# A change to a kernel

A Trainium2 kernel in raw Bass for eight cores. Each change is traced through the code before it is run; then its result is given, and at the end why.

## The inputs

From the reference program:

~~~python
D_MODEL = 1024
BATCH = 8
SEQ = 4096
DEPTH = 1
DA_HEADS = 4
DA_V_DIM = D_MODEL // (2 * DA_HEADS)
DA_HEAD_DIM = DA_V_DIM // 2
A_QK = DA_HEADS * 2 * DA_HEAD_DIM
A_V = DA_HEADS * DA_V_DIM
Q_BLOCK = 128
GLA_HEADS = 4
GLA_DV = D_MODEL // (2 * GLA_HEADS)
GLA_DK = GLA_DV // 2
B_QK = GLA_HEADS * GLA_DK
B_V = GLA_HEADS * GLA_DV
GLA_GATE_RANK = 16
GLA_TAU = 16.0
GLA_CHUNK = 64
RMS_EPS = 1e-6
SPLITS = (A_QK, A_QK, A_V, A_V,
          B_QK, B_QK, B_V, B_V, GLA_GATE_RANK,
          D_MODEL, D_MODEL)
D_IN = sum(SPLITS)
kernel_name = 'hybrid_diffattn_gla_gated_merge'
def setup_inputs(seed: int = 0) -> dict:
    key = jax.random.key(seed)
    ks = jax.random.split(key, 16)
    L = DEPTH
    nrm = jax.random.normal
    f32 = jnp.float32
    return {
        'x': nrm(ks[0], (BATCH, SEQ, D_MODEL), f32),
        'g_pre': 1.0 + 0.05 * nrm(ks[1], (L, D_MODEL), f32),
        'w_in': nrm(ks[2], (L, D_MODEL, D_IN), f32) * D_MODEL ** -0.5,
        'lam_q1': 0.1 * nrm(ks[3], (L, DA_HEAD_DIM), f32),
        'lam_k1': 0.1 * nrm(ks[4], (L, DA_HEAD_DIM), f32),
        'lam_q2': 0.1 * nrm(ks[5], (L, DA_HEAD_DIM), f32),
        'lam_k2': 0.1 * nrm(ks[6], (L, DA_HEAD_DIM), f32),
        'g_sub_a': 1.0 + 0.05 * nrm(ks[7], (L, DA_V_DIM), f32),
        'w_alpha': nrm(ks[8], (L, GLA_GATE_RANK, B_QK), f32) * GLA_GATE_RANK ** -0.5,
        'b_alpha': 0.1 * nrm(ks[9], (L, B_QK), f32),
        'g_sub_b': 1.0 + 0.05 * nrm(ks[10], (L, GLA_DV), f32),
        'w_up_a': nrm(ks[11], (L, A_V, D_MODEL), f32) * A_V ** -0.5,
        'w_up_b': nrm(ks[12], (L, B_V, D_MODEL), f32) * B_V ** -0.5,
        'w_out': nrm(ks[13], (L, D_MODEL, D_MODEL), f32) * D_MODEL ** -0.5,
        'g_post': 1.0 + 0.05 * nrm(ks[14], (L, D_MODEL), f32),
    }
~~~

## The kernel

This version passes the check below. Parts that the changes do not touch are left out, as marked.

~~~python
import math
from contextlib import ExitStack
import numpy as np
import ml_dtypes
import concourse.bass as bass
import concourse.mybir as mybir
from concourse.bass_utils import run_bass_kernel_spmd
F32 = mybir.dt.float32
BF16 = mybir.dt.bfloat16
AF = mybir.ActivationFunctionType
ALU = mybir.AluOpType
AX = mybir.AxisListType
S = 4096
D = 1024
T = 512
NT = S // T
LAST = NT - 1
DIN = 5648
EPS = 1e-6
LAM_INIT = 0.8 - 0.6 * math.exp(-0.3 * 0)
SLOPES = [2.0 ** (-8.0 * (h + 1) / 4) for h in range(4)]
# ... lines 22 to 27 stand in the diff
for _nm, _col in (("QA", C_QA), ("KA", C_KA)):
    for _p in range(2):
        PIECES[f"{_nm}{_p}"] = ("fm", _col + 256 * _p)
# ... lines 31 to 41 left out
PID = {nm: i for i, nm in enumerate(PIECES)}
QKV = ["QA0", "QA1", "KA0", "KA1", "VA0", "VA1"]
# ... lines 44 to 47 left out
def loads():
    seq = [(nm, 1) for nm in QKV[4:6] + QKV[0:4]] + [(nm, 0) for nm in Z_PIECES + G_PIECES]
    for t in range(1, NT):
        seq += [(nm, t - 1) for nm in E_FIRST] + [(nm, t) for nm in Z_PIECES] + [(nm, t - 1) for nm in E_PIECES]
        seq += [(nm, t) for nm in G_PIECES]
        if t < LAST:
            seq += [(nm, t + 1) for nm in QKV]
    seq += [(nm, LAST) for nm in E_FIRST + ["GA1", "GB1", "U0", "GA2", "GB2", "U1", "GA3", "GB3", "U2", "U3"] + [f"WO{i}" for i in range(4)]]
    return seq
LOADS = loads()
# ... lines 58 to 63 stand in the diff
    return {"QA": ("q", t, 2 * p + 1), "KA": ("k", t, 2 * p + 1), "VA": ("v", t, 3), "ZA": ("za", t, 3), "VB": ("vb", t, 3),
            "ZB": ("zb", t, 3), "QB": ("qkb", t, 2 * p + 1), "GA": ("ga", t, 2 * p + 1), "GB": ("gb", t, 2 * p + 1),
            "U": ("ub", t, 2 * p + 1), "WO": ("wo", t, 3, 1)}[nm[:-1]]
def convs_of(i):
    order = sorted(FIRST.values())
    n = 0
    for j in order:
        per = 2 if PIECES[LOADS[j][0]][0] == "fm" else 1
        if j == i:
            return [list(range(n + per * q, n + per * q + per)) for q in range(4)]
# ... lines 74 to 85 left out
MODEL_ENGINES = ("pe", "act", "dve", "pool", "sp")
LATENCY = {"pe": 0.144, "act": 0.025, "dve": 0.025, "pool": 0.07, "sp": 0.04}
# ... lines 88 to 97 left out
class ModelEngine:
    def __init__(self, model, name):
# ... lines 100 to 103 left out
        self.last = None
# ... lines 105 to 107 left out
    def wait_ge(self, *event):
        self.settle()
        self.need = max(self.need, self.model.time_of(event))
    def on(self, part, *event):
        part.need = max(part.need, self.model.time_of(event))
        return part
    def part(self, time):
        self.settle()
        self.last = Part(time, self.need)
        self.need = 0.0
        return self.last
    def settle(self):
        p = self.last
        if p is None:
            return
        self.last = None
        start = max(self.now, p.need + LATENCY[self.name])
        end = start + p.time
        self.now = end - 0.06
        if self.name == "pe":
            self.now, end = end, end + 0.166
        elif self.name == "sp":
            self.now = start + 0.43
            self.model.dma = max(self.model.dma, start + 1.0) + p.time
            end = self.model.dma + 0.9
        self.since = start
        for e in p.events:
            self.model.when[e] = end
    def matmul(self, out, lhsT, rhs, start, stop, skip_group_check=False):
        tiles = (128 // lhsT.shape[0]) * (128 // out.shape[0])
        switch = 0.095 if (tiles > 1) != self.tiled else 0.0
        self.tiled = tiles > 1
        return self.part(out.free_size() / 2400.0 / tiles + 0.0025 + switch)
    def transpose(self, out, in_, identity):
        return self.matmul(out, in_, identity, True, True)
    def activation(self, out, in_, func, scale=1.0, bias=0.0, accum_out=None):
# ... lines 144 to 147 left out
        return self.part(0.065 + 0.00104 * out.free_size() + load + staged + (0.09 if accum_out is not None else 0.0))
# ... lines 149 to 172 left out
    def dma_start(self, out, in_):
        return self.part(min(out.nbytes(), in_.nbytes()) / 250000.0)
class Model:
# ... lines 176 to 182 left out
    def inc(self, part, sem, *events, by=1):
        part.events += events
    def time_of(self, event):
        return self.when.get(event, 0.0)
# ... lines 187 to 193 left out
    def late(self, events):
        events = [e for n in events for e in ([n] if isinstance(n, tuple) else n())]
        return max([self.when.get(e, self.now("pe") + 50.0) + LATENCY["pe"] - self.now("pe") for e in events] + [0.0])
# ... lines 197 to 203 stand in the diff
    chains = []
    def chain_off(key, *steps):
        chains.append([key, list(steps), None])
    def advance(c):
        _, _, fn = c[1].pop(0)
        c[2] = None
        if not c[1]:
            chains.remove(c)
        fn()
    def is_due(c):
        e, needs, _ = c[1][0]
# ... lines 215 to 221 left out
        if c[2] is None:
            c[2] = t
        return now(e) <= t + SLACK or t > c[2] + PATIENCE
    def run_due():
        again = True
        while again:
            again = False
            for c in list(chains):
                if c in chains and is_due(c):
# ... lines 231 to 240 stand in the diff
                while len(c[1]) > left:
                    advance(c)
    idle = ["f0", "f1", "q0", "q1", "q2"]
# ... lines 244 to 248 left out
    def take():
        b = min(idle, key=bank_time)
        idle.remove(b)
        uses[b] += 1
        return b, uses[b] - 1
    def give(bn):
        idle.append(bn[0])
# ... lines 256 to 259 left out
    xs = {"loaded": 0, "limit": 1, "extra": False}
# ... lines 261 to 270 left out
    def x_load(done=None):
        if done is not None:
            del x_owner[done]
        while xs["loaded"] < min(len(XROWS), xs["limit"]):
            i = xs["loaded"]
            k = x_free(i)
            if k is None:
# ... lines 278 to 280 left out
            put("x_load", i, k, x_before.get(k))
            x_before[k] = i
            xs["loaded"] += 1
            g = XROWS[i]
            if XROWS.index(g) == i:
# ... lines 286 to 295 left out
    def x_take(g, again=False):
        i = XROWS.index(g)
        if again:
            i = XROWS.index(g, i + 1)
        assert i < xs["loaded"]
        return i
# ... lines 302 to 308 stand in the diff
    def stage_piece(i):
        nm = LOADS[i][0]
        parts = []
        for part in range(4):
            n = count["stage"]
            count["stage"] += 1
            put("stage_load", i, part, n)
            for half in range(2 if PIECES[nm][0] == "fm" else 1):
                parts.append(("conv", i, part, half, n))
# ... lines 318 to 324 stand in the diff
    def flush(keep):
        while len(pend) > keep:
            for p in pend.pop(0)[1]:
                run_part(p)
    def store(slot):
        put("w_store", owed.pop(slot)[1])
    def convert():
        while pend and mode["ahead"]:
            p = pend[0][1][0]
# ... lines 334 to 338 left out
            run_part(pend[0][1].pop(0))
            if not pend[0][1]:
                pend.pop(0)
    def tick():
        convert()
        if mode["calm"]:
            for slot in list(owed):
                owed[slot][0] += 1
                if owed[slot][0] > 3:
# ... lines 348 to 367 stand in the diff
        return i
    def weights_in(names):
        def events():
            i = ring["used"]
            res = []
            for j in range(i, i + len(names)):
                res += [("conv", c) for q in convs_of(j) for c in q] if FIRST[LOADS[j][0]] == j else [("w_load", j)]
# ... lines 375 to 382 stand in the diff
            def f():
                if lo == 0:
                    st["b"] = take()
                group(lo, hi, *st["b"])
                if hi == n:
# ... lines 388 to 397 left out
    def before(units, fn, *more):
        c, f0, needs, banks = units[0]
        return [(c, lambda: (fn(), f0()), [*needs, *more], banks)] + units[1:]
# ... lines 401 to 404 left out
    def rows_in(t):
        return [("hT", 4 * t + s) for s in range(4)]
    def fm_chain(key, t, jj, load_of, evict):
        return chain(8, lambda lo, hi, *b: put("fm", key, t, jj, load_of(), lo, hi, *b), evict, rows_in(t))
    def fm_piece(kind, t, nm, p, ev):
        st = {}
        units = []
        for jj in range(2):
            j = 2 * p + jj
            units += fm_chain((kind, t, j), t, jj, lambda: st["i"], lambda *b, j=j: put(ev, t, j, *b))
        return then(before(units, lambda: st.update(i=acquire(nm)), weights_in([nm])), release)
    def tm_row(kind, t, s, loads_of, ev):
        return chain(8, lambda lo, hi, *b: put("tm", (kind, t, s), t, s, *loads_of(), lo, hi, *b), lambda *b: put(ev, t, s, *b), [("hT", 4 * t + s)])
    def tm_chunk(kind, t, names, ev):
# ... lines 419 to 422 left out
        return then(before(units, lambda: st.update(i=[acquire(n) for n in names]), weights_in(names)), lambda: release(2))
# ... lines 424 to 435 left out
        put("a_tr", 4 * t + s, *once())
    def rows_done(t):
# ... lines 438 to 444 stand in the diff
    def bstep(c, needs, *args):
        return (c, lambda: put(*args, *once()), needs, 1)
    def u_glaproj(t):
        u_lr = chain(8, lambda lo, hi, *b: put("lr", t, lo, hi, *b), lambda *b: put("lr_out", t, *b), rows_in(t), cost=0.08)
# ... lines 449 to 451 left out
        alpha = before(alpha, lambda: finish("fin", t - 1, 1), *stored(1))
# ... lines 453 to 461 left out
        qku = fm_piece("qkb", t, "QB0", 0, "qkb_out") + fm_piece("qkb", t, "QB1", 1, "qkb_out")
        return u_lr, vbu[0:2] + alpha + vbu[2:] + zbu + before(qku, lambda: finish("decay", t), ("eblast", t))
    def core_units(t, k, scrap):
# ... lines 465 to 472 left out
        for s in range(4):
            core += [bstep(0.45 * k, [("khT", t, 1)], "g_at", t, s)]
            core += before([bstep(0.46 * k, [("ATs", t, s), ] + ([("stbf", t if s else t - 1, (s - 1) % 4)] if t + s else [])
# ... lines 476 to 482 left out
    def u_e(t):
        last = t == LAST
        order = []
        for p in range(4):
            st = {}
            gates = []
            own = last and p % 2 == 0
            for j in range(2):
                jj = 2 * p + j
                for nm in ("a", "b"):
                    u = fm_chain(("g" + nm, t, jj), t, j, lambda st=st, nm=nm: st[nm],
                                 lambda *b, nm=nm, jj=jj, own=own: put("gate_out", t, nm, jj, own, *b))
                    if j == 0:
                        u = before(u, lambda st=st, nm=nm, p=p: st.update({nm: acquire(f"G{nm.upper()}{p}")}), weights_in([nm]))
# ... lines 497 to 499 left out
            for j in range(2):
                jj = 2 * p + j
                for nm in ("a", "b"):
                    u = chain(4, lambda lo, hi, *b, st=st, nm=nm, jj=jj: put("up", nm, t, jj, st["u"], *b),
                              lambda *b, nm=nm, jj=jj, own=own: put("up_out", nm, t, jj, own, *b),
                              [("gaT", t, k) for k in range(4)] if nm == "a" else [("gbT", t, 3)])
                    if j == 0 and nm == "a":
                        u = before(u, lambda st=st, p=p: (heads_done(t), st.update(u=acquire(f"U{p}"))), weights_in("U"))
                    if nm == "b":
                        u = before(u, lambda: finish("ew", t, 3))
# ... lines 510 to 585 left out
    def pass_time(wait):
        first = None
        for c in chains:
            e, needs, _ = c[1][0]
            if all(n in model.when for n in needs):
                at = max([model.when[n] for n in needs] + [0.0])
                at = max(at + LATENCY["pe"], now("pe") + bank_late(1)) if e == "pe" else max(at, now(e))
                if first is None or at < first[0]:
                    first = (at, c)
        if pend and mode["ahead"]:
            p = pend[0][1][0]
            at = max(model.time_of(("staged", p[4])), now(conv_by(count["conv"]))) if p[0] == "conv" else 0.0
            if first is None or at < first[0]:
                first = (at, None)
        if first is None or first[0] >= now("pe") + wait:
            return False
        if first[1] is not None:
            advance(first[1])
        else:
            run_part(pend[0][1].pop(0))
            if not pend[0][1]:
                pend.pop(0)
        return True
    def run_stage(attend, segments):
        length = [sum(u[0] for u in attend) + 0.1, sum(u[0] for m, s in segments for u in m + s)]
        done = [0.0, 0.0]
        for main, side in segments:
            parts = [sum(u[0] for u in main), sum(u[0] for u in side)]
            gone = [0.0, 0.0]
            while main or side:
                ahead = done[1] / length[1] - done[0] / length[0]
                far = [gone[0] / max(parts[0], 0.1), 0.6 * gone[1] / max(parts[1], 0.1)]
                choice = [(max(-ahead, 0.0) * DRIFT, 0, attend)] if attend else []
                for k, units in ((0, main), (1, side)):
                    if units:
                        choice.append((max(ahead, 0.0) * DRIFT + max(far[k] - far[1 - k], 0.0) * SIDE if main and side else max(ahead, 0.0) * DRIFT,
                                       k + 1, units))
                def waits(c):
# ... lines 624 to 627 left out
                    if u[3] == 4 and all(units[0][3] for units in (main, side) if units):
                        first = now("pe") + wait + 0.45
                        wait += max(min(bank_late(5) + now("pe"), max(first, now("act")) + 0.75) - first - 0.2, 0.0)
# ... lines 631 to 647 left out
    def get(*names):
        for nm in names:
            st[nm] = acquire(nm)
    def pro_fm(kind, t, nm):
# ... lines 652 to 656 left out
        return units if t else before(units, lambda: get(nm), weights_in([nm]))
    def pro_qkv(t):
        rows = [tm_row("v", t, s, lambda: (st["VA0"], st["VA1"]), "v_out") for s in range(4)]
        q = pro_fm("q", t, "QA0") + pro_fm("q", t, "QA1")
        k = pro_fm("k", t, "KA0") + pro_fm("k", t, "KA1")
        if t == 0:
            rows[0] = before(rows[0], lambda: get("VA0", "VA1"), weights_in(["VA0", "VA1"]))
            return sum(rows, []) + q + k
        return then(sum(rows, []), lambda: release(2)) + then(q, lambda: release(2)) + then(k, lambda: release(2))
    mode["ahead"] = True
# ... lines 667 to 669 left out
    w_next()
    w_next()
    x_limit(4)
# ... lines 673 to 684 stand in the diff
    last_e = u_e(LAST)
    for t in range(NT):
# ... lines 687 to 695 stand in the diff
                def products(p):
                    sums = [("free", 1, 4 * p[0] + p[1] - 1)] if p[2] == 0 and p[0] + p[1] > 0 else []
                    sums += [("sz", "za", 0, 3)] if p[0] == 0 and p[1] > 1 else []
                    return 0.45, lambda: pv(*p), sums + [("P", *p, m) for m in range(2)], 0
                if prev:
                    attend.append(products(prev[0]))
                attend.append((0.85, lambda h=h, kb=kb: scores(t, h, kb), [("KT", kb // 4, h), ("QT", t, h)], 4))
                if prev:
                    attend[-1:] = then(attend[-1:], products(prev[1])[1])
                prev = [(t, h, kb), (t, h, kb + 1)]
        run_stage(attend, stage_units(t))
        if t == 0:
            put("constants", 2)
            x_limit(len(XROWS))
    pv(*prev[0])
    pv(*prev[1])
    mode["tail"] = True
    run_units(last_e[0][4:] + last_e[1] + u_f(LAST))
    for s in range(4):
# ... lines 715 to 721 stand in the diff
    def __init__(self, known):
        self.known = known
        self.value = {}
        self.count = {}
        self.sems = {}
    def inc(self, ins, sem, *events, by=1):
        ins.then_inc(self.sems[sem], by)
        self.count[sem] = self.count.get(sem, 0) + by
        for e in events:
            assert e not in self.value, e
            self.value[e] = (sem, self.count[sem])
# ... lines 733 to 736 left out
class Queue:
    def __init__(self, engine, counts):
        self.engine = engine
        self.counts = counts
        self.held = {}
    def wait_ge(self, *event):
        sem, value = self.counts.at(event)
        if self.held.get(sem, 0) < value:
            self.engine.wait_ge(self.counts.sems[sem], value)
            self.held[sem] = value
    def on(self, ins, *event):
        sem, value = self.counts.at(event)
        if self.held.get(sem, 0) < value:
            ins._wait_ge(self.counts.sems[sem], value)
            self.held[sem] = value
        return ins
def _build(known=None):
    nc = bass.Bass("TRN2", target_bir_lowering=False)
    def din(name, shape, dt=F32):
        return nc.dram_tensor(name, shape, dt, kind="ExternalInput").ap()
# ... lines 757 to 762 left out
    smalls_d = din("smalls", [128, 12])
# ... lines 764 to 771 left out
    wsc = nc.dram_tensor("wsc", [30, 128, PCOL], BF16).ap()
    counts = Counts(known)
    with ExitStack() as es:
# ... lines 775 to 778 left out
        KT = SB("KT", [128, 4, S], BF16)
        V = SB("V", [128, 4 * NT, 4, 130], BF16)
        wring = SB("wring", [128, NSLOT, PCOL], BF16)
# ... lines 782 to 785 left out
        hT = [SB(f"hT{i}", [128, 8, T], BF16) for i in range(2)]
        QT = [SB(f"QT{i}", [128, 4, T], BF16) for i in range(2)]
        yT = SB("yT", [128, 8, T], BF16)
        szB = yT[:, 0:4, :]
        khT = yT[:, 4:6, :]
# ... lines 791 to 800 left out
        PT = [SB(f"PT{i}", [128, 2, 512], BF16) for i in range(2)]
# ... lines 802 to 816 left out
        smalls = SB("smalls", [128, 12], F32)
# ... lines 818 to 838 left out
        wlr_st = ztmp[:, 256:512].rearrange("p (kc c) -> p kc c", kc=8)
        BANK = {n: PSM(n, [128, 512], F32) for n in ("q0", "q1", "q2", "f0", "f1", "oa0", "oa1", "oa2")}
        poa = [BANK[f"oa{i}"] for i in range(3)]
        tmpo_h = tmpo[:].rearrange("p (a m) c -> p a m c", m=2)
        V_rows = V[:].rearrange("p a b c -> p (a b c)")
        XBUF = ([xb[i][:] for i in range(3)] + [scr[:, 2 * i:2 * i + 2, :].rearrange("p a b -> p (a b)") for i in range(3)]
# ... lines 845 to 850 stand in the diff
        def z_buf(s):
            zp = 2 * ((s + 2) % 3)
            return scr[:, zp:zp + 2, :]
        for nm in ENGINE_SEMS + DMA_SEMS:
            counts.sems[nm] = es.enter_context(nc.semaphore(nm))
        block = es.enter_context(nc.Block())
        def bview(b):
# ... lines 858 to 869 stand in the diff
            if kind == "up":
                return dst, src, lams[:, 6 + part // 2:7 + part // 2]
            return dst, src, None
        def tensor_program(engine, C):
# ... lines 874 to 877 left out
            def weights(i, part):
                if FIRST[LOADS[i][0]] != i:
                    pe.wait_ge("w_load", i)
# ... lines 881 to 883 left out
            def fm(key, t, jj, i, lo, hi, b, n):
                if lo == 0:
                    bank_free(b, n)
                    for s in range(4):
                        pe.wait_ge("hT", 4 * t + s)
# ... lines 889 to 895 stand in the diff
            def tm(key, t, s, i0, i1, lo, hi, b, n):
                if lo == 0:
                    bank_free(b, n)
                    pe.wait_ge("hT", 4 * t + s)
                for k in range(lo, hi):
# ... lines 901 to 907 stand in the diff
                bank_free(b, n)
                j = jj % 2
                if nm == "b":
                    pe.wait_ge("gbT", t, 3)
                for k in range(4):
                    if nm == "a":
                        pe.wait_ge("gaT", t, k)
# ... lines 915 to 921 stand in the diff
                    bank_free(b, n)
                for k in range(lo, hi):
                    pe.wait_ge("yT", t, k)
# ... lines 925 to 931 stand in the diff
            def lr(t, lo, hi, b, n):
                if lo == 0:
                    bank_free(b, n)
                    pe.wait_ge("setup")
                    for s in range(4):
                        pe.wait_ge("hT", 4 * t + s)
                for k in range(lo, hi):
                    g, half = k % 4, k // 4
                    mm = engine.matmul(out=BANK[b][32 * g:32 * g + 32, :], lhsT=wlr[:, 2 * g + half, :], rhs=hT[t % 2][:, 2 * g + half, :],
                                       start=half == 0, stop=half == 1)
                if hi == 8:
                    inc(mm, "pe_group", ("full", b, n))
            def alpha(t, c, b, n):
                bank_free(b, n)
                pe.wait_ge("lrT", t)
                mm = engine.matmul(out=BANK[b][:, :], lhsT=walpha[:, c * 128:(c + 1) * 128], rhs=lrT, start=True, stop=True)
                inc(mm, "pe_group", ("full", b, n))
            def a_tr(g, b, n):
# ... lines 950 to 954 left out
                for kc in range(8):
                    mm = engine.transpose(out=v[:, kc, :], in_=hb[g % 2][:, kc * 128:(kc + 1) * 128], identity=ident[:])
                inc(mm, "pe_group", ("full", b, n), ("mm", "a_tr", g))
            def scores(t, h, kb, todo):
                for k, m, b, n in todo:
# ... lines 960 to 962 left out
                    pe.wait_ge("KT", k // 4, h)
                    pe.wait_ge("QT", t, h)
                    mm = engine.matmul(out=BANK[b][:, c0:512], lhsT=KT[64 * m:64 * m + 64, h, k * 128:(k + 1) * 128],
                                       rhs=QT[t % 2][64 * m:64 * m + 64, h, c0:512], start=True, stop=True)
                    if r < 0:
                        inc(mm, "pe_scores", ("full", b, n))
                for k, m, b, n in todo:
                    r = k - 4 * t
                    if r >= 0:
                        pe.wait_ge("const", 1)
                        mm = engine.matmul(out=BANK[b][:, 128 * r:128 * r + 128], lhsT=ident[:, :], rhs=negm[:, :], start=False, stop=True,
                                           skip_group_check=True)
                        inc(mm, "pe_scores", ("full", b, n))
# ... lines 976 to 982 stand in the diff
                        i = 2 * a + m
                        bank, lo = i // 3, (i % 3) * 130
                        if kb == 0 and i in (0, 4, 6) and 4 * t + h > 0:
                            pe.wait_ge("free", bank, 4 * t + h - 1)
                        mm = engine.matmul(out=poa[bank][:, lo:lo + 129], lhsT=PT[kb % 2][:, m, a * 128:(a + 1) * 128], rhs=V[:, kb, h, 0:129],
                                           start=kb == 0 and i in (0, 4, 6), stop=False, skip_group_check=True)
                        events = []
                        if r >= 1 and i == (2, 5, 7)[r - 1]:
                            events.append(("heads", t, h, r - 1))
                        if kb % 2 == 1 and i == 7:
                            events.append(("pv", t, h, kb))
                        if events:
                            inc(mm, "pe_heads", *events)
            def p4(t, h, b, n):
# ... lines 997 to 999 left out
                for a in range(4):
                    mm = engine.transpose(out=v[:, a, :], in_=gtA[h % 2][:, a, :], identity=ident[:])
                inc(mm, "pe_group", ("full", b, n))
            def g_khat(t, b, n):
# ... lines 1004 to 1006 left out
                for s in range(4):
                    for c in range(2):
                        mm = engine.transpose(out=v[:, c * 4 + s, :], in_=khT[:, c, s * 128:(s + 1) * 128], identity=ident[:])
                inc(mm, "pe_group", ("full", b, n))
            def g_at(t, s, b, n):
                bank_free(b, n)
                pe.wait_ge("khT", t, 1)
                for c in range(2):
                    mm = engine.matmul(out=BANK[b][:, c * 256:(c + 1) * 256], lhsT=ktT[:, c, s * 128:(s + 1) * 128],
                                       rhs=qtT[:, c, :, s * 128:(s + 1) * 128], start=True, stop=True)
                inc(mm, "pe_group", ("full", b, n))
            def g_o(t, s, b, n):
# ... lines 1019 to 1023 left out
                for hd in range(4):
                    c, hh = hd // 2, hd % 2
                    sl = slice(hd * 128, (hd + 1) * 128)
                    engine.matmul(out=BANK[b][:, sl], lhsT=qtT[:, c, hh, s * 128:(s + 1) * 128], rhs=stbf[:, c, :], start=True, stop=False)
                    pe.wait_ge("ATs", t, s)
                    mm = engine.matmul(out=BANK[b][:, sl], lhsT=ATs[:, hd, :], rhs=vb[:, s, sl], start=False, stop=True)
                inc(mm, "pe_group", ("full", b, n))
            def g_s(t, s, b, n):
                bank_free(b, n)
                pe.wait_ge("khat", t)
                for c in range(2):
                    for hh in range(2):
                        hd = 2 * c + hh
                        mm = engine.matmul(out=BANK[b][64 * hh:64 * hh + 64, c * 128:(c + 1) * 128], lhsT=khat[:, s, c, 64 * hh:64 * hh + 64],
                                           rhs=vb[:, s, hd * 128:(hd + 1) * 128], start=True, stop=True)
                inc(mm, "pe_group", ("full", b, n))
            def g_tr(t, s, b, n):
# ... lines 1041 to 1043 left out
                for hd in range(4):
                    mm = engine.transpose(out=v[:, hd, :], in_=gtB[:, hd, :], identity=ident[:])
                inc(mm, "pe_group", ("full", b, n))
# ... lines 1047 to 1049 left out
        def scalar_program(engine, C):
            act, inc = C.queue(engine), C.inc
            def setup():
                ins = act.on(engine.activation(out=lams[:, 2:4], in_=lams[:, 0:2], func=AF.Exp), "lam_sums")
                inc(ins, "act_out", ("lam_exps",))
            def conv(i, part, half, n_stage, n):
# ... lines 1056 to 1065 stand in the diff
                    act.wait_ge("const", 0)
                ins = act.on(engine.activation(out=dst, in_=src, func=AF.Copy, scale=0.5 if sc is None else sc), "staged", n_stage)
                inc(ins, "act_out", ("conv", n))
            def a_stat(g, i, k):
                if g >= 4:
                    act.wait_ge("mm", "a_tr", g - 2)
# ... lines 1072 to 1076 left out
            def a_tr(g, b, n):
                if g % 2 == 1:
                    ins = act.on(engine.activation(out=hT[g // 4 % 2][:, :, (g % 4) * 128:(g % 4 + 1) * 128], in_=bview(b), func=AF.Copy),
                                 "full", b, n)
                    inc(ins, "act_out", ("free", b, n), ("hT", g))
            def silu(kind, t, s, b, n):
# ... lines 1083 to 1088 left out
                ins = act.on(engine.activation(out=ztmp[:], in_=BANK[b][:, :], func=AF.Tanh, scale=0.5), "full", b, n)
# ... lines 1090 to 1094 left out
            def alpha(t, c, b, n):
# ... lines 1096 to 1100 left out
                ins = act.on(engine.activation(out=gl[c], in_=BANK[b][:, :], func=AF.Exp, scale=-1.0, bias=nbal[:, c:c + 1]), "full", b, n)
# ... lines 1102 to 1115 left out
            def gate_out(t, nm, jj, own, b, n):
                if own and jj >= 4 or not own and jj >= (6 if t == LAST else 2):
                    act.wait_ge("yT", t, jj - (4 if t == LAST else 2))
# ... lines 1119 to 1122 left out
                ins = act.on(engine.activation(out=gate_buf(nm, t, jj, own), in_=BANK[b][:, :], func=AF.Tanh, scale=0.5), "full", b, n)
                inc(ins, "act_out", ("free", b, n), ("gate", nm, t, jj))
            def wo_out(t, s, hh, b, n):
# ... lines 1126 to 1130 left out
                ins = act.on(engine.activation(out=junk[:, :], in_=BANK[b][:, :], func=AF.Square, accum_out=ssz[:, i:i + 1]), "full", b, n)
                inc(ins, "act_out", ("ssz", t, s, hh))
            def scores(t, h, kb, todo):
                for k, m, b, n in todo:
                    r = k - 4 * t
                    c0 = 0 if r < 0 else 128 * r
                    if (k, m) == (kb + 1, 0) and (t, h, kb) != (0, 0, 0):
                        act.wait_ge("pv", *((t, h, kb - 1) if kb else (t, h - 1, 4 * t + 3) if h else (t - 1, 3, 4 * t - 1)))
                    ins = act.on(engine.activation(out=PT[k % 2][:, m, c0:512], in_=BANK[b][:, c0:512], func=AF.Exp,
                                                   bias=SLOPES[h] * (128.0 * r - 129.0), scale=1.0), "full", b, n)
                    inc(ins, "act_exp", ("free", b, n), ("P", t, h, k, m))
            does = {"setup": setup, "conv": conv, "a_stat": a_stat, "a_tr": a_tr, "za_out": za_out, "zb_out": zb_out, "alpha": alpha,
                    "soft": soft, "decay": decay, "gate_out": gate_out, "wo_out": wo_out, "scores": scores}
            return does
# ... lines 1145 to 1152 stand in the diff
                inc(ins, "dve_out", ("ones", part))
            def setup():
                dve.wait_ge("const", 1)
# ... lines 1156 to 1165 left out
                engine.tensor_scalar(out=nbal[:], in0=smalls[:, 10:12], scalar1=-1.0, scalar2=None, op0=ALU.mult)
                for c, f in ((0, (1.0 - LAM_INIT) * 0.5), (1, 0.5)):
                    engine.tensor_scalar(out=lams[:, 6 + c:7 + c], in0=smalls[:, 8 + c:9 + c], scalar1=f, scalar2=None, op0=ALU.mult)
                engine.tensor_copy(out=walpha[:], in_=walpha_st)
                ins = engine.tensor_tensor(out=wlr[:], in0=wlr_st, in1=smalls[:, 0:8].unsqueeze(2).to_broadcast([128, 8, 32]), op=ALU.mult)
                inc(ins, "dve_out", ("setup",))
                ones(0)
            def conv(i, part, half, n_stage, n):
# ... lines 1174 to 1183 stand in the diff
                    dve.wait_ge("const", 0)
                    ins = engine.tensor_scalar(out=dst, in0=src, scalar1=sc, scalar2=1.0, op0=ALU.mult, op1=ALU.mult)
                inc(dve.on(ins, "staged", n_stage), "dve_out", ("conv", n))
# ... lines 1187 to 1190 left out
            def a_norm(g, i, k):
                if g >= 2:
                    dve.wait_ge("mm", "a_tr", g - 2)
# ... lines 1194 to 1197 left out
            def a_tr(g, b, n):
                if g % 2 == 0:
                    ins = dve.on(engine.tensor_copy(out=hT[g // 4 % 2][:, :, (g % 4) * 128:(g % 4 + 1) * 128], in_=bview(b)), "full", b, n)
                    inc(ins, "dve_out", ("free", b, n), ("hT", g))
            def q_out(t, j, b, n):
                ins = dve.on(engine.tensor_scalar(out=QT[t % 2][:, j, :], in0=BANK[b][:, :], scalar1=0.125, scalar2=None, op0=ALU.mult),
                             "full", b, n)
                inc(ins, "dve_out", ("free", b, n), ("QT", t, j))
            def k_out(t, j, b, n):
                ins = dve.on(engine.tensor_copy(out=KT[:, j, t * T:(t + 1) * T], in_=BANK[b][:, :]), "full", b, n)
                inc(ins, "dve_out", ("free", b, n), ("KT", t, j))
            def v_out(t, s, b, n):
# ... lines 1210 to 1212 left out
                ins = dve.on(engine.tensor_tensor(out=V[:, g, :, 0:128], in0=BANK[b][:, :].rearrange("p (h c) -> p h c", c=128),
                                                  in1=eft[:, :].unsqueeze(2).to_broadcast([128, 4, 128]), op=ALU.mult), "full", b, n)
                inc(ins, "dve_out", ("free", b, n), ("V", g))
            def silu(kind, dst, t, s, b, n):
                ins = dve.on(engine.scalar_tensor_tensor(out=dst[:, s, :], in0=ztmp[:], scalar=1.0, in1=BANK[b][:, :], op0=ALU.add,
# ... lines 1218 to 1225 left out
            def lr_out(t, b, n):
                ins = dve.on(engine.tensor_copy(out=lrT, in_=BANK[b][:, :]), "full", b, n)
# ... lines 1228 to 1241 left out
            def vb_out(t, s, b, n):
                ins = dve.on(engine.tensor_copy(out=vb[:, s, :], in_=BANK[b][:, :]), "full", b, n)
                inc(ins, "dve_out", ("free", b, n), ("vb", t, s))
            def qkb_out(t, j, b, n):
# ... lines 1246 to 1248 left out
                if j < 2:
                    for hh in range(2):
                        r = slice(64 * hh, 64 * hh + 64)
                        ins = dve.on(engine.scalar_tensor_tensor(out=qtT[r, c, hh, :], in0=BANK[b][r, :], scalar=0.125, in1=eb[c][r, :],
# ... lines 1253 to 1291 left out
            def g_ew1(t, s, scrap):
                sl = slice(s * 4, (s + 1) * 4)
                if scrap:
# ... lines 1295 to 1297 left out
                    ready = ("g_ew1", t, s)
                else:
                    ready = ("o_sums", s)
# ... lines 1301 to 1335 left out
            def evac(t, h, bank):
                n = 3 if bank < 2 else 2
                i0 = 3 * bank
                src = poa[bank][:, 0:n * 130].rearrange("p (i c) -> p i c", c=130)
# ... lines 1340 to 1342 left out
                for m in range(2):
                    first = (i0 + m) % 2
# ... lines 1345 to 1369 left out
        def pool_program(engine, C):
# ... lines 1371 to 1424 left out
            def up_out(nm, t, jj, own, b, n):
                if nm == "b":
# ... lines 1427 to 1429 left out
                    inc(ins, "pool_out", ("yT", t, jj))
# ... lines 1431 to 1461 left out
        def sync_program(engine, C):
            sp, inc = C.queue(engine), C.inc
            def constants(part):
                items = (((ident, ident_d), (smalls, smalls_d), (eft, ef_d)),
                         ((ztmp, w_alr), (lamv_st, lamv_d), (tri, tri_d), (negm, negm_d), (rmask, rmask_d)), ((gpost, gpost_d),))[part]
                for n, (dst, src) in enumerate(items):
                    ins = engine.dma_start(out=dst if dst is lamv_st else dst[:], in_=src)
                    inc(ins, f"const{part}", *([("const", part)] if n == len(items) - 1 else []), by=16)
            def x_load(i, k, before):
                g = XROWS[i]
                if before is None and k == 7:
                    sp.wait_ge("conv", NCONV - 1)
                    sp.wait_ge("conv", NCONV - 2)
                ins = engine.dma_start(out=XBUF[k], in_=x[g * 128:(g + 1) * 128, :])
                if before is not None:
                    sp.on(ins, "x_done", before)
                inc(ins, f"x{k}", ("x", i), by=16)
            def stage_load(i, part, n):
                nm = LOADS[i][0]
                kind, place = PIECES[nm][0:2]
                dst = STG[n % NSTG]
                if n >= NSTG:
                    for c in stage_readers[n - NSTG]:
                        sp.wait_ge("conv", c)
                if kind == "fm":
                    src = w_in[part * 256:(part + 1) * 256, place:place + 256].rearrange("(k p) c -> p k c", p=128)
                    dst = dst.rearrange("p (k c) -> p k c", k=2)
                elif kind == "tm":
                    kc = 4 * PIECES[nm][2] + part
                    src = w_in[kc * 128:(kc + 1) * 128, place:place + 512]
                elif kind == "up":
                    w, k2 = (w_up_a, w_up_b)[part // 2], part % 2
                    src = w[k2 * 256:(k2 + 1) * 256, place * 256:(place + 1) * 256].rearrange("(k p) c -> p k c", p=128)
                    dst = dst.rearrange("p (k c) -> p k c", k=2)
                else:
                    kc, hh = 2 * place + part // 2, part % 2
                    src = w_out[kc * 128:(kc + 1) * 128, hh * 512:(hh + 1) * 512]
                inc(engine.dma_start(out=dst, in_=src), f"stg{n % NSTG}", ("staged", n), by=16)
# ... lines 1500 to 1512 stand in the diff
                inc(ins, f"out{s % 3}", ("out", t, s), by=16)
            stage_readers = {}
            def conv(i, part, half, n_stage, n):
                stage_readers.setdefault(n_stage, []).append(n)
            def ends():
                for s in range(1, 4):
                    sp.wait_ge("out", LAST, s)
            does = {"conv": conv, "ends": ends, "constants": constants, "x_load": x_load, "stage_load": stage_load, "w_store": w_store, "w_load": w_load, "fin": fin}
# ... lines 1521 to 1537 left out
def _host_consts():
# ... lines 1539 to 1543 left out
    rmask = np.ones((128, 512), np.float32)
# ... lines 1545 to 1553 left out
def kernel(x, g_pre, w_in, lam_q1, lam_k1, lam_q2, lam_k2, g_sub_a, w_alpha, b_alpha, g_sub_b, w_up_a, w_up_b, w_out, g_post):
# ... lines 1555 to 1559 left out
    smalls = np.zeros((128, 12), f)
    smalls[:, 0:8] = np.asarray(g_pre, f)[0].reshape(8, 128).T
    smalls[:, 8] = np.asarray(g_sub_a, f)[0]
    smalls[:, 9] = np.asarray(g_sub_b, f)[0]
    smalls[:, 10:12] = np.asarray(b_alpha, f)[0].reshape(2, 128).T
# ... lines 1565 to 1569 left out
    shared = {
# ... lines 1571 to 1575 left out
        "smalls": smalls,
# ... lines 1577 to 1584 left out
~~~

## The check

Each version is built for the chip and then run in the instruction-level simulator with its race detector on. The run must end, and the outputs must be finite and agree with the reference within bounds. A version can fail by a data race, a semaphore race, a deadlock, NaN or inf, wrong values, a read of memory that it has not written, or a refusal by the build. The simulator fills memory that was never written with NaN and refuses most reads of bytes that still belong to an earlier tile.

## Change 1, to the kernel above

~~~diff
--- before.py
+++ after.py
@@ -22,6 +22,7 @@
 C_QA, C_KA, C_VA, C_ZA, C_QB, C_KB, C_VB, C_ZB, C_LR, C_GA, C_GB = 0, 512, 1024, 1536, 2048, 2304, 2560, 3072, 3584, 3600, 4624
 NEG = -30000.0
 NSLOT = 7
+NEXTRA = 4
 NSTG = 16
 PCOL = 2048
 PIECES = {}
@@ -58,6 +59,20 @@
 FIRST = {}
 for _i, (_nm, _t) in enumerate(LOADS):
     FIRST.setdefault(_nm, _i)
+def slots():
+    end = min(LOADS.index((nm, 2)) for nm in QKV)
+    ready = list(range(NSLOT + NEXTRA))
+    last = {}
+    slot, prev = [], []
+    for i in range(len(LOADS)):
+        s = next(s for s in ready if s < NSLOT or i < end)
+        ready.remove(s)
+        slot.append(s)
+        prev.append(last.get(s))
+        last[s] = i
+        ready.append(s)
+    return slot, prev
+SLOT, PREV = slots()
 def last_group(i):
     nm, t = LOADS[i]
     p = int(nm[-1])
@@ -197,7 +212,7 @@
 def schedule(model):
     plan = []
     now = model.now
-    mode = {"calm": False, "ahead": False, "tail": False, "opening": False}
+    mode = {"calm": False, "ahead": False, "tail": False, "first": True}
     def put(*step):
         plan.append(step)
         model.run(*step)
@@ -231,10 +246,8 @@
                     advance(c)
                     again = True
         convert()
-        while mode["opening"] and ring["loaded"] < NSLOT and len(pend) < 4:
-            w_next()
-            if ring["loaded"] == 6:
-                x_limit(8)
+        if not mode["first"]:
+            fill()
     def finish(*key, left=0):
         for c in list(chains):
             if c[0] == key:
@@ -302,7 +315,7 @@
     def x_limit(n):
         xs["limit"] = n
         x_load()
-    ring = {"loaded": 0, "used": 0}
+    ring = {"loaded": 0, "used": 0, "released": 0}
     pend = []
     owed = {}
     count = {"stage": 0, "conv": 0}
@@ -318,7 +331,7 @@
         return parts + [("owe", i)]
     def run_part(p):
         if p[0] == "owe":
-            owed[p[1] % NSLOT] = [0, p[1]]
+            owed[SLOT[p[1]]] = [0, p[1]]
         else:
             put(*p, count["conv"])
             count["conv"] += 1
@@ -348,20 +361,27 @@
                     store(slot)
     def w_next():
         i = ring["loaded"]
-        if i >= len(LOADS):
-            flush(0)
-            return
-        if i % NSLOT in owed:
-            store(i % NSLOT)
+        if SLOT[i] in owed:
+            store(SLOT[i])
         if FIRST[LOADS[i][0]] == i:
             flush(3)
             pend.append((i, stage_piece(i)))
         else:
             put("w_load", i)
         ring["loaded"] += 1
+        if ring["loaded"] == 6:
+            x_limit(8)
+    def fill():
+        while ring["loaded"] < len(LOADS):
+            i = ring["loaded"]
+            if PREV[i] is not None and PREV[i] >= ring["released"] or FIRST[LOADS[i][0]] == i and len(pend) > 3:
+                return
+            w_next()
     def acquire(nm):
         i = ring["used"]
-        assert LOADS[i][0] == nm and i < ring["loaded"], nm
+        while ring["loaded"] <= i:
+            w_next()
+        assert LOADS[i][0] == nm, nm
         while pend and pend[0][0] <= i:
             flush(len(pend) - 1)
         ring["used"] += 1
@@ -375,8 +395,8 @@
             return res
         return events
     def release(n=1):
-        for _ in range(n):
-            w_next()
+        ring["released"] += n
+        fill()
     def chain(n, group, evict, needs, more=(), cost=0.26):
         st = {}
         def part(lo, hi):
@@ -438,7 +458,7 @@
         for s in range(4):
             finish("row", t, s)
     def u_qkv(t):
-        return (before(fm_piece("q", t, "QA0", 0, "q_out"), lambda: rows_done(t)) + fm_piece("q", t, "QA1", 1, "q_out") + fm_piece("k", t, "KA0", 0, "k_out")
+        return (before(fm_piece("q", t, "QA0", 0, "q_out"), lambda: (rows_done(t), put("ones", 1) if t == 2 else None)) + fm_piece("q", t, "QA1", 1, "q_out") + fm_piece("k", t, "KA0", 0, "k_out")
                 + fm_piece("k", t, "KA1", 1, "k_out") + tm_chunk("v", t, QKV[4:6], "v_out"))
     def step(c, *args):
         return (c, lambda: put(*args), (), 0)
@@ -673,12 +693,8 @@
     w_next()
     put("constants", 1)
     chain_off(("setup",), ("dve", [("const", 1)], lambda: put("setup")))
-    mode["opening"] = True
+    mode["first"] = False
     run_stage([], [(pro_qkv(0), [])])
-    while ring["loaded"] < NSLOT:
-        w_next()
-    x_limit(8)
-    mode["opening"] = False
     finish("setup")
     mode["calm"] = True
     prev = []
@@ -687,9 +703,9 @@
         if t == 2:
             xs["extra"] = True
         if t == 3:
-            put("ones", 1)
+            put("ones", 2)
         if t == 7:
-            put("ones", 2)
+            put("ones", 3)
         attend = []
         for h in range(4):
             for kb in range(0, 4 * t + 4, 2):
@@ -715,7 +731,7 @@
         finish("fin", LAST, s)
     put("ends")
     return plan
-DMA_SEMS = ([f"stg{i}" for i in range(NSTG)] + [f"w_store{i}" for i in range(NSLOT)] + [f"w_load{i}" for i in range(NSLOT)]
+DMA_SEMS = ([f"stg{i}" for i in range(NSTG)] + [f"w_store{i}" for i in range(NSLOT + NEXTRA)] + [f"w_load{i}" for i in range(NSLOT + NEXTRA)]
             + [f"const{i}" for i in range(3)] + [f"x{i}" for i in range(8)] + [f"out{i}" for i in range(3)])
 ENGINE_SEMS = ["pe_group", "pe_scores", "pe_heads", "act_exp", "act_out", "dve_out", "pool_out"]
 class Counts:
@@ -845,6 +861,22 @@
                 + [tmpo[:].rearrange("p a b -> p (a b)"), V_rows[:, 28 * 520:28 * 520 + 2048].bitcast(F32)])
         STG = ([KT[:, i // 2, 2048 + (i % 2) * 1024:2048 + (i % 2 + 1) * 1024].bitcast(F32) for i in range(8)]
                + [V_rows[:, 16 * 520 + i * 1024:16 * 520 + (i + 1) * 1024].bitcast(F32) for i in range(8)])
+        V_ring = V_rows[:, 8 * 520:8 * 520 + 2 * PCOL]
+        def weight(i, c, n):
+            s = SLOT[i]
+            if s < NSLOT:
+                return wring[:, s, c:c + n]
+            if s < NSLOT + 2:
+                return KT[:, 2 * (s - NSLOT) + c // 1024, 1024 + c % 1024:1024 + c % 1024 + n]
+            return V_ring[:, (s - NSLOT - 2) * PCOL + c:(s - NSLOT - 2) * PCOL + c + n]
+        def weight_dma(i):
+            s = SLOT[i]
+            kept = wsc[PID[LOADS[i][0]]]
+            if s < NSLOT:
+                return kept, wring[:, s, :]
+            if s < NSLOT + 2:
+                return kept.rearrange("p (a b) -> p a b", a=2), KT[:, 2 * (s - NSLOT):2 * (s - NSLOT) + 2, 1024:2048]
+            return kept, V_ring[:, (s - NSLOT - 2) * PCOL:(s - NSLOT - 1) * PCOL]
         def gate_buf(nm, t, jj, own):
             src = hT[(t + 1) % 2][:].rearrange("p a b -> p (a b)").bitcast(F32).rearrange("p (a b) -> p a b", a=4) if own else scr
             return src[:, (0 if nm == "a" else 2) + jj % 2, :]
@@ -858,12 +890,11 @@
             return BANK[b][:, :].bitcast(BF16).rearrange("p (k c) -> p k c", c=128)
         def conv_io(i, part, half, n_stage):
             kind = PIECES[LOADS[i][0]][0]
-            base = wring[:, i % NSLOT, :]
             src = STG[n_stage % NSTG]
             if kind == "fm":
                 kc = 2 * part + half
-                return base[:, kc * 256:(kc + 1) * 256], src[:, half * 256:(half + 1) * 256], smalls[:, kc:kc + 1]
-            dst = base[:, part * 512:(part + 1) * 512]
+                return weight(i, kc * 256, 256), src[:, half * 256:(half + 1) * 256], smalls[:, kc:kc + 1]
+            dst = weight(i, part * 512, 512)
             if kind == "tm":
                 kc = 4 * PIECES[LOADS[i][0]][2] + part
                 return dst, src, smalls[:, kc:kc + 1]
@@ -889,7 +920,7 @@
                 for k in range(lo, hi):
                     weights(i, k // 2)
                     c = k * 256 + jj * 128
-                    mm = engine.matmul(out=BANK[b][:, :], lhsT=wring[:, i % NSLOT, c:c + 128], rhs=hT[t % 2][:, k, :], start=k == 0,
+                    mm = engine.matmul(out=BANK[b][:, :], lhsT=weight(i, c, 128), rhs=hT[t % 2][:, k, :], start=k == 0,
                                        stop=k == 7)
                 if hi == 8:
                     inc(mm, "pe_group", ("full", b, n), ("mm",) + key)
@@ -901,7 +932,7 @@
                     i, kk = (i0, i1)[k // 4], k % 4
                     weights(i, kk)
                     mm = engine.matmul(out=BANK[b][:, :], lhsT=hT[t % 2][:, k, s * 128:(s + 1) * 128],
-                                       rhs=wring[:, i % NSLOT, kk * 512:(kk + 1) * 512], start=k == 0, stop=k == 7)
+                                       rhs=weight(i, kk * 512, 512), start=k == 0, stop=k == 7)
                 if hi == 8:
                     inc(mm, "pe_group", ("full", b, n), ("mm",) + key)
             def up(nm, t, jj, i, b, n):
@@ -915,7 +946,7 @@
                     weights(i, (0 if nm == "a" else 2) + k // 2)
                     c = (0 if nm == "a" else 1024) + k * 256 + j * 128
                     src = gaT[t % 2] if nm == "a" else gbT
-                    mm = engine.matmul(out=BANK[b][:, :], lhsT=wring[:, i % NSLOT, c:c + 128], rhs=src[:, k, :], start=k == 0, stop=k == 3)
+                    mm = engine.matmul(out=BANK[b][:, :], lhsT=weight(i, c, 128), rhs=src[:, k, :], start=k == 0, stop=k == 3)
                 inc(mm, "pe_group", ("full", b, n), ("mm", "u" + nm, t, jj))
             def wo(t, s, hh, i4, lo, hi, b, n):
                 if lo == 0:
@@ -925,7 +956,7 @@
                     i = i4[k // 2]
                     weights(i, (k % 2) * 2 + hh)
                     c = (k % 2) * 1024 + hh * 512
-                    mm = engine.matmul(out=BANK[b][:, :], lhsT=yT[:, k, s * 128:(s + 1) * 128], rhs=wring[:, i % NSLOT, c:c + 512],
+                    mm = engine.matmul(out=BANK[b][:, :], lhsT=yT[:, k, s * 128:(s + 1) * 128], rhs=weight(i, c, 512),
                                        start=k == 0, stop=k == 7)
                 if hi == 8:
                     inc(mm, "pe_group", ("full", b, n), ("mm", "wo", t, s, hh))
@@ -976,7 +1007,7 @@
             def pv(t, h, kb):
                 r = kb - 4 * t
                 pe.wait_ge("V", kb)
-                pe.wait_ge("ones", 0 if kb < 16 else 1 if kb < 28 else 2)
+                pe.wait_ge("ones", 0 if kb < 8 else 1 if kb < 16 else 2 if kb < 28 else 3)
                 for m in range(2):
                     pe.wait_ge("P", t, h, kb, m)
                     for a in range(max(r, 0), 4):
@@ -1056,10 +1087,10 @@
                 if conv_by(n) != "act":
                     return
                 dst, src, sc = conv_io(i, part, half, n_stage)
-                if i >= NSLOT:
-                    act.wait_ge("mm", *last_group(i - NSLOT))
-                    if FIRST[LOADS[i - NSLOT][0]] == i - NSLOT:
-                        act.wait_ge("w_store", i - NSLOT)
+                if PREV[i] is not None:
+                    act.wait_ge("mm", *last_group(PREV[i]))
+                    if FIRST[LOADS[PREV[i]][0]] == PREV[i]:
+                        act.wait_ge("w_store", PREV[i])
                 if PIECES[LOADS[i][0]][0] == "up":
                     act.wait_ge("setup")
                 elif sc is not None:
@@ -1145,8 +1176,14 @@
         def vector_program(engine, C):
             dve, inc = C.queue(engine), C.inc
             def ones(part):
-                lo, hi = ((0, 16), (16, 28), (28, 32))[part]
+                lo, hi = ((0, 8), (8, 16), (16, 28), (28, 32))[part]
                 if part == 1:
+                    for s in range(NSLOT, NSLOT + NEXTRA):
+                        for i in [i for i in range(len(LOADS)) if SLOT[i] == s]:
+                            dve.wait_ge("mm", *last_group(i))
+                            if FIRST[LOADS[i][0]] == i:
+                                dve.wait_ge("w_store", i)
+                if part == 2:
                     dve.wait_ge("conv", NCONV - 1)
                 for hd in range(4):
                     ins = engine.tensor_copy(out=V[:, lo:hi, hd, 128], in_=eft[:, hd:hd + 1].to_broadcast([128, hi - lo]))
@@ -1174,10 +1211,10 @@
                 if conv_by(n) != "dve":
                     return
                 dst, src, sc = conv_io(i, part, half, n_stage)
-                if i >= NSLOT:
-                    dve.wait_ge("mm", *last_group(i - NSLOT))
-                    if FIRST[LOADS[i - NSLOT][0]] == i - NSLOT:
-                        dve.wait_ge("w_store", i - NSLOT)
+                if PREV[i] is not None:
+                    dve.wait_ge("mm", *last_group(PREV[i]))
+                    if FIRST[LOADS[PREV[i]][0]] == PREV[i]:
+                        dve.wait_ge("w_store", PREV[i])
                 if sc is None:
                     ins = engine.tensor_scalar(out=dst, in0=src, scalar1=0.5, scalar2=None, op0=ALU.mult)
                 else:
@@ -1500,13 +1537,15 @@
             def w_store(i):
                 for c in convs_of(i)[3][-1:] + [convs_of(i)[3][-1] - 1]:
                     sp.wait_ge("conv", c)
-                inc(engine.dma_start(out=wsc[PID[LOADS[i][0]]], in_=wring[:, i % NSLOT, :]), f"w_store{i % NSLOT}", ("w_store", i), by=16)
+                kept, ring = weight_dma(i)
+                inc(engine.dma_start(out=kept, in_=ring), f"w_store{SLOT[i]}", ("w_store", i), by=16)
             def w_load(i):
-                if FIRST[LOADS[i - NSLOT][0]] == i - NSLOT:
-                    sp.wait_ge("w_store", i - NSLOT)
+                kept, ring = weight_dma(i)
+                if FIRST[LOADS[PREV[i]][0]] == PREV[i]:
+                    sp.wait_ge("w_store", PREV[i])
                 sp.wait_ge("w_store", FIRST[LOADS[i][0]])
-                ins = sp.on(engine.dma_start(out=wring[:, i % NSLOT, :], in_=wsc[PID[LOADS[i][0]]]), "mm", *last_group(i - NSLOT))
-                inc(ins, f"w_load{i % NSLOT}", ("w_load", i), by=16)
+                ins = sp.on(engine.dma_start(out=ring, in_=kept), "mm", *last_group(PREV[i]))
+                inc(ins, f"w_load{SLOT[i]}", ("w_load", i), by=16)
             def fin(t, s, i, k):
                 g = 4 * t + s
                 ins = sp.on(engine.dma_start(out=out[g * 128:(g + 1) * 128, :], in_=z_buf(s).rearrange("p a b -> p (a b)")), "fin", t, s)
~~~

### Trace

1. Hunks in order.
 - `NEXTRA = 4` sits beside the 7 slots of `wring`.
 - `slots()` builds `SLOT` and `PREV`.
 - `mode["first"]` replaces `opening`, and `run_due` calls `fill()`.
 - `ring["released"]` is added; `owed` is keyed by `SLOT`; `w_next`, `fill`, `acquire` and `release` change.
 - `u_qkv` puts `("ones", 1)` at t == 2; the later parts become 2 and 3.
 - `w_store` and `w_load` semaphores grow to 11 each.
 - `weight`, `weight_dma` and `V_ring` place four slots in KT columns 1024:2048 and in V.
 - `fm`, `tm`, `up`, `wo` and `conv_io` use `weight`.
 - `pv` waits by four parts.
 - Both `conv`s and `w_load` use `PREV`, `w_store` uses `SLOT`; `ones` gets new bounds and waits.

2. Load indices. `loads()` gives QKV at 0-5. The store holds 30 pieces (`wsc` is [30, ...]); QKV takes 6, ZA 2, VB/ZB/QB 6, and GA, GB, U, WO 16. So Z is taken as 6-7 and G(0) as 8-13. Then `E_FIRST` (two entries, by the closing list) is 14-15, Z(1) 16-17, the other E pieces 18-31, G(1) 32-37 and QKV(2) 38-43. The constants' own lines are left out; the count fits. `end` is 38.

3. Slots by hand. While i < 38 the head of `ready` is taken, so slot i % 11: load 0 in slot 0, load 10 in slot 10, load 11 in slot 0 with `PREV` 0. The extra slots 7-10 hold loads 7-10, 18-21 and 29-32. At 38 the queue reads 5,6,7,8,9,10,0,1,2,3,4; `s < NSLOT or i < end` skips 7-10, so 38 takes 5 (PREV 27), 39 takes 6 (28), 40 takes 0 (33), 44 takes 4 (37). From there it is a ring of 7. `PREV` never falls, so `PREV[i] >= ring["released"]` is a usable test. The first eleven loads have `PREV` None, and all are first uses, so `w_load` never indexes with None.

4. Bytes of the extra slots. `V_rows[:, 8 * 520:8 * 520 + 2 * PCOL]` is elements 4160 to 8256; V rows 8-15 end at 8320, and staging starts at 16*520 = 8320. No overlap. KT slot 7 takes heads 0-1, slot 8 heads 2-3, columns 1024:2048; staging starts at 2048. `c % 1024` with pieces of 128, 256 or 512 never crosses 1024. In `weight_dma`, `kept.rearrange("p (a b) -> p a b", a=2)` is [128,2,1024], the shape of the KT view, with partitions in dim 0 alone, as the Trainium skill asks of SBUF operands. All operands are bf16 SBUF, legal for matmul, conversion and DMA.

5. Do attention data for t = 0 or 1 touch those bytes? `k_out` writes `t * T:(t + 1) * T`, at most column 1023 for t = 1; V rows for t ≤ 1 are 0-7. `ones(0)` now stops at row 8, so column 128 of rows 8-15 is not written into the bytes of slots 9 and 10. Had it kept 16, the weights of slots 9 and 10 would have overwritten ones there.

6. First reuse by attention: `k_out` and `v_out` for t = 2. Both are DVE. Are the last weight reads finished? `ones(1)` is put inside the first unit of QA0(2), and it runs `dve.wait_ge("mm", *last_group(i))` for every load in slots 7-10, plus `w_store` for first uses. The last is load 32 (a reload, matmul wait only). The waits stand on DVE's own queue before any later DVE write. ACT conversions and the `w_load` DMA are covered through the matmul, which waited on them; the store read is covered by its own wait. `q_out` writes QT only. A race here closes.

7. Can that wait deadlock? A wait on a step earlier in the plan is harmless. Acquires follow `LOADS`, and the outer `before` puts `ones` ahead of the acquire of QA0(2). The old version already required 32 releases before load 38 existed, so the WO groups precede it; G(1) precedes by load order. The stage layout is left out. Stores of 29-31 come from `tick` after four counts, long before.

8. Is `ones(1)` before its first reader? `pv` waits part 1 for kb 8-15, first met in the t = 2 attend; `u_qkv(2)` belongs to the stage before. Parts 2 and 3 keep the old positions, and part 2 keeps `dve.wait_ge("conv", NCONV - 1)`. Every row 0-31 gets its column.

9. Reuse within the ring. `conv` waits `mm` of `PREV` and its store; `w_load` does likewise. Load 32 into slot 10: PREV 21, a first use, so `w_store` 21 and its matmul are awaited. Load 33 and later have the same form. Stores and loads on one semaphore are spaced by those waits, so no two of these DMAs share a semaphore in flight. The total is 59 named semaphores against the 256 on the core, of which some are reserved.

10. A sharper question: `w_load(i)` waits `w_store` of the first load of that name on SP itself. Must that store already be on SP's queue? Load 16 (ZA0) needs the store of load 6 in slot 6, whose next occupant is 17, after 16. So `SLOT[i] in owed` does not force it, and only `tick` can. If it were late, SP would wait on its own later DMA. Load 16 needs `PREV` 5 released, the last of the six in `pro_qkv(1)`, and load 15 needs at most three pending, so 6-11 are converted. Loads 11 and up are put only after the first release inside stage 0, when `calm` is set, and each piece takes about 4 µs of modelled DMA (1 MiB at 250000 per µs). Many units, each presumably a tick, lie between; the store comes after four. Load 17 needs ZA released after its four rows, which also gives load 7 its ticks. Closes by count, not by a forcing line.

11. Staging reuse. `fill` stops at `len(pend) > 3`, and `w_next` keeps `flush(3)`, so at most 4 pieces of 4 parts, 16 buffers, are outstanding; `stage_readers[n - NSTG]` exists. The dropped `flush(0)` at the list's end is unneeded: first uses end at 31, and `acquire` flushes them.

12. `acquire` may force `w_next`. Distance to `PREV` is at least 7, and at most six pieces are seen held together (QKV in the opening), so the forced load's matmul wait is on emitted work. `x_limit(8)` fires once, when `loaded` is 6, as before.

13. Weighing. No certain fault was found. The riskiest new access is `k_out`/`v_out` for t = 2 over the borrowed KT and V bytes, closed by `dve.wait_ge("mm", *last_group(i))` in `ones(1)`. The residue is the store of load 6 against load 16, a hang if the ticks fell short, and an unseen use of `opening`. The forecast is a pass.

Verdict before the run: it passes the check (chance of passing: 85 in 100).

### Result

The version passed the check. It also gave the right result on a Trainium2 chip.

## Why change 1 passed

A near version deadlocked:

~~~text
DeadlockException: Deadlock detected!
simulate(): machine quiescent with 8 timeline(s) still parked — deadlock:
  Core 0: DVE waits for PE, PE waits for DVE.
  Core 0: DVE is stuck at I-15563 (EventSemaphore, just after kernel.py:1338): pe_group (Sem100) is 151 and must be >= 156. PE I-1855 (Matmult, kernel.py:923) would add 1, but comes 9 instructions after I-1846, where PE is stuck; 616 more instructions would add to it.
[cut]
~~~

From that version to this one:

~~~diff
--- before.py
+++ after.py
@@ -61,5 +61,5 @@
     FIRST.setdefault(_nm, _i)
 def slots():
-    end = LOADS.index((QKV[4], 2))
+    end = min(LOADS.index((nm, 2)) for nm in QKV)
     ready = list(range(NSLOT + NEXTRA))
     last = {}
~~~

The riskiest access is the first attention write over the borrowed weight slots. In `ones(1)`, DVE waits for every load in slots 7 to 10: `dve.wait_ge("mm", *last_group(i))`. `u_qkv` puts that step before `QA0` of tile 2 is acquired. Its wait needs only earlier work if no load at or after tile 2's first QKV load holds a borrowed slot.

`end = min(LOADS.index((nm, 2)) for nm in QKV)` gives 38, so slots 7 to 10 end with loads 29 to 32. Their matmuls stand earlier in the plan.

In the near version `QKV[4]` is `VA0`, so `end` is 42. Loads 40 and 41, `KA0` and `KA1` of tile 2, take slots 7 and 8. `ones(1)` then also waits for `("k", 2, 1)`, a matmul that comes after the q groups. It is the sixth group of tile 2 on the five banks in `idle`, so some group up to it reuses a bank that DVE frees in `q_out` or `k_out`, queued behind that same wait.

The message fits. DVE waits for `pe_group` 156 at 151, and the `fm` matmul that would raise it stands behind a stuck PE instruction. Likely the first q group was done, leaving three q and two k groups, which is five; the message does not name the groups.

The deciding rule comes from the code: a wait on an in-order queue must not need work that depends on later entries of that queue.

The trace in hindsight. The forecast was right. Steps 3, 6 and 7 decided it: the extra slots end with load 32, and `ones(1)` precedes the acquire of `QA0` for tile 2. The recounts hold: `PREV` of 38, 39, 40 and 44 is 27, 28, 33 and 37; V elements run from 4160 to 8256; 59 semaphores. No step that the verdict rests on proved false. Step 12's "as before" is loose: the old code also called `x_limit(8)` a second time, after the opening stage. Step 7 relied on the left-out stage layout. Step 10's tick count was an estimate, since the calls of `tick` are not printed. The passing run settles for this plan the doubt about load 6's store against load 16, and the unseen use of `opening`. The trace did not say what a later `end` would do.

To carry over. When a buffer is lent until a cutoff, list the last borrower under that cutoff. Check that the wait which reclaims the buffer needs only work that can finish without later entries of the waiting engine's queue.
